# A change to a kernel

A Trainium2 kernel in Tile. Each change is traced through the code before it is run; then its result is given, and at the end why.

## The inputs

From the reference program:

~~~python
D_MODEL = 1024
BATCH = 1
SEQ = 512
DEPTH = 1
MEM_LEN = 256
N_BRANCH = 3
MIX_W = D_MODEL // 2
CONV_K = 3
SB_HEADS = 8
SB_HEAD_DIM = MIX_W // SB_HEADS
SB_BLOCK = 128
RET_HEADS = 4
RET_HEAD_DIM = MIX_W // RET_HEADS
RET_CHUNK = 128
XA_HEADS = 4
XA_HEAD_DIM = D_MODEL // XA_HEADS
D_FF = 4 * D_MODEL
ROPE_BASE = 10000.0
EPS = 1e-6
SPLIT_POINTS = tuple(MIX_W * i for i in range(1, 11))
IN_COLS = 10 * MIX_W + N_BRANCH * D_MODEL
kernel_name = "hybrid_gated_conv_stickbreak_retention_block"
_drawn_inputs = setup_inputs
def setup_inputs(seed: int = 0) -> dict:
    key = jax.random.key(seed)
    ks = jax.random.split(key, 20)
    f32 = jnp.float32
    def nrm(k, shape, scale):
        return jax.random.normal(k, shape, f32) * scale
    return {
        "x": nrm(ks[0], (BATCH, SEQ, D_MODEL), 1.0),
        "mem": nrm(ks[1], (BATCH, MEM_LEN, D_MODEL), 1.0),
        "norm_mix_g": 1.0 + nrm(ks[2], (DEPTH, D_MODEL), 0.02),
        "w_in": nrm(ks[3], (DEPTH, D_MODEL, IN_COLS), D_MODEL ** -0.5),
        "b_gate": nrm(ks[4], (DEPTH, N_BRANCH, D_MODEL), 0.02),
        "conv_w": nrm(ks[5], (DEPTH, CONV_K, MIX_W), CONV_K ** -0.5),
        "conv_b": nrm(ks[6], (DEPTH, MIX_W), 0.02),
        "ret_norm_g": 1.0 + nrm(ks[7], (DEPTH, MIX_W), 0.02),
        "w_branch": nrm(ks[8], (DEPTH, N_BRANCH, MIX_W, D_MODEL), MIX_W ** -0.5),
        "w_o": nrm(ks[9], (DEPTH, D_MODEL, D_MODEL), D_MODEL ** -0.5),
        "norm_xa_g": 1.0 + nrm(ks[10], (DEPTH, D_MODEL), 0.02),
        "norm_mem_g": 1.0 + nrm(ks[11], (DEPTH, D_MODEL), 0.02),
        "w_xq": nrm(ks[12], (DEPTH, D_MODEL, D_MODEL), D_MODEL ** -0.5),
        "w_xkv": nrm(ks[13], (DEPTH, D_MODEL, 2 * D_MODEL), D_MODEL ** -0.5),
        "w_xo": nrm(ks[14], (DEPTH, D_MODEL, D_MODEL), D_MODEL ** -0.5),
        "norm_mlp_g": 1.0 + nrm(ks[15], (DEPTH, D_MODEL), 0.02),
        "w_up": nrm(ks[16], (DEPTH, D_MODEL, D_FF), D_MODEL ** -0.5),
        "w_down": nrm(ks[17], (DEPTH, D_FF, D_MODEL), D_FF ** -0.5),
        "final_g": 1.0 + nrm(ks[18], (D_MODEL,), 0.02),
    }
def setup_inputs(seed=0):
    import zlib
    import numpy as np
    out = dict(_drawn_inputs(seed))
    spreads = {}
    factors = {'b_gate': 8.0,
     'conv_b': 5.815,
     'ret_norm_g': 8.0,
     'norm_xa_g': 8.0,
     'norm_mem_g': 8.0,
     'norm_mlp_g': 9.959,
     'final_g': 8.51}
    for name, (base, spread) in spreads.items():
        noise = np.random.default_rng([zlib.crc32(name.encode()), seed]).standard_normal(out[name].shape)
        drawn = base * np.exp(spread * noise) if base else spread * noise
        out[name] = __import__('jax').numpy.asarray(drawn.astype(out[name].dtype))
    for name, factor in factors.items():
        out[name] = (out[name] * factor).astype(out[name].dtype)
    return out
~~~

## The kernel

This version passes the check below.

~~~python
from contextlib import ExitStack
import numpy as np
import concourse.bass as bass
import concourse.tile as tile
from concourse import mybir
from concourse.masks import make_identity
from concourse._compat import with_exitstack
F32 = mybir.dt.float32
F32R = mybir.dt.float32r
AF = mybir.ActivationFunctionType
ALU = mybir.AluOpType
P = 128
T = 512
D = 1024
KT = D // P
NT = T // P
MEM = 256
W = 512
SBH, SBD = 8, 64
RH, RD = 4, 128
XH, XD = 4, 256
FF = 4096
EPS = 1e-6
CW = 1024
C_BG, C_CW, C_CB, C_RG = 0, 24, 36, 40
C_N = 44
UNITS, SCRS = 31, 12
RAWS, WBUFS, AHEAD = 3, 5, 1
@with_exitstack
def trunk_kernel(ctx: ExitStack, tc: tile.TileContext, x, mem, par, rot, dqd, kdec, g_mix, g_xa, g_mem, g_mlp,
                 g_fin, w_in, w_br, w_o, w_xq, w_xk, w_xv, w_xo, w_up, w_down, out):
    nc = tc.nc
    te, act, dve, pool = nc.tensor, nc.scalar, nc.vector, nc.gpsimd
    const = ctx.enter_context(tc.tile_pool(name="const", bufs=1))
    wpool = ctx.enter_context(tc.tile_pool(name="wpool", bufs=1))
    upool = ctx.enter_context(tc.tile_pool(name="upool", bufs=1))
    spool = ctx.enter_context(tc.tile_pool(name="spool", bufs=1))
    small = ctx.enter_context(tc.tile_pool(name="small", bufs=4))
    psum = ctx.enter_context(tc.tile_pool(name="psum", bufs=4, space=bass.MemoryType.PSUM))
    def unit(name, shape=(P, 2, 512), dt=F32R):
        return upool.tile(list(shape), dt, name=name, tag="u", bufs=UNITS)
    def scr(name, shape=(P, 512), dt=F32):
        return spool.tile(list(shape), dt, name=name, tag="s", bufs=SCRS)
    def mmps(name="mm"):
        return psum.tile([P, 512], F32, name=name, tag="mm", bufs=4)
    def atps(name="at"):
        return psum.tile([P, 512], F32, name=name, tag="at", bufs=4)
    class Split:
        def __init__(self, name, n, cols=512):
            self.per = 1024 // cols
            self.n, self.cols = n, cols
            self.h = [unit(name + "_h", (P, self.per, cols)) for _ in range(n // self.per)]
            self.l = [unit(name + "_l", (P, self.per, cols)) for _ in range(n // self.per)]
        def __call__(self, k):
            return self.h[k // self.per][:, k % self.per, :], self.l[k // self.per][:, k % self.per, :]
        def span(self, k, n, sl):
            assert k % self.per + n <= self.per
            u, o = k // self.per, k % self.per
            return self.h[u][:, o:o + n, sl], self.l[u][:, o:o + n, sl]
    ident = const.tile([P, P], F32, name="ident")
    make_identity(nc, ident)
    half = const.tile([P, 4], F32, name="half")
    pool.memset(half, -0.5)
    ones = const.tile([P, 512], F32, name="ones")
    pool.memset(ones, 1.0)
    prm = const.tile([P, C_N], F32, name="prm")
    kdt = const.tile([P, RH], F32, name="kdt")
    def load_g(g, eng=None):
        g_bc = unit("g_bc", (P, D), F32)
        (eng or act).dma_start(out=g_bc, in_=g.rearrange("(o d) -> o d", o=1).broadcast_to([P, D]))
        return g_bc
    def load_x():
        xs = [unit("x", (P, D), F32) for _ in range(NT)]
        for t in range(NT):
            act.dma_start(out=xs[t], in_=x[t * P:(t + 1) * P, :])
        return xs
    class Stream:
        def __init__(self, keys):
            self.keys = keys
            self.raw, self.parts = {}, {}
            self.nd = self.ns = 0
        def load(self, n):
            while self.nd < min(n, len(self.keys)):
                raw = wpool.tile([P, CW], F32, name="w_raw", bufs=RAWS)
                t, c = self.keys[self.nd]
                nc.sync.dma_start(out=raw, in_=t[c])
                self.raw[self.nd] = raw
                self.nd += 1
        def pump(self, i, ahead):
            while self.ns < min(len(self.keys), i + ahead):
                self.load(self.ns + RAWS)
                raw = self.raw.pop(self.ns)
                wh = wpool.tile([P, CW], F32R, name="w_hi", bufs=WBUFS)
                wl = wpool.tile([P, CW], F32R, name="w_lo", bufs=WBUFS)
                act.copy(out=wh, in_=raw)
                dve.tensor_tensor(out=wl, in0=raw, in1=wh.bitcast(F32), op=ALU.subtract)
                self.parts[self.ns] = (wh, wl)
                self.ns += 1
    plan = []
    def item(fn, *chunks):
        plan.append((chunks, fn))
    def capture(build):
        n = len(plan)
        build()
        got = plan[n:]
        del plan[n:]
        return got
    def run_plan():
        keys, index = [], {}
        for chunks, _ in plan:
            for t, c in chunks:
                k = (t.tensor.name, c)
                if k not in index:
                    index[k] = len(keys)
                    keys.append((t, c))
        st = S["stream"] = Stream(keys)
        done = 0
        for chunks, fn in plan:
            if chunks:
                ids = [index[(t.tensor.name, c)] for t, c in chunks]
                new = max(done, max(ids) + 1)
                st.pump(new, AHEAD)
                done = new
                fn(*[st.parts[i] for i in ids])
            else:
                fn()
        plan.clear()
    def split(hi, lo, src):
        act.copy(out=hi, in_=src)
        dve.tensor_tensor(out=lo, in0=src, in1=hi.bitcast(F32), op=ALU.subtract)
    def split_scaled(hi, lo, src, s):
        act.activation(out=hi, in_=src, func=AF.Copy, scale=s)
        dve.scalar_tensor_tensor(out=lo, in0=src, scalar=s, in1=hi.bitcast(F32),
                                 op0=ALU.mult, op1=ALU.subtract)
    def mm3(ps, lh, ll, rh, rl, first, last):
        te.matmul(ps, lh, rh, start=first, stop=False)
        te.matmul(ps, lh, rl, start=False, stop=False)
        te.matmul(ps, ll, rh, start=False, stop=last)
    def wv(w, a):
        return [t.rearrange("p (a b) -> p a b", a=a) for t in w]
    def proj_t(ps, w, a, sl=slice(None), nk=8, c0=0):
        wh, wl = wv(w, nk)
        for k in range(nk):
            ah, al = a(k)
            mm3(ps, wh[:, k, c0:c0 + P], wl[:, k, c0:c0 + P], ah[:, sl], al[:, sl], k == 0, k == nk - 1)
    def proj_m(ps, ws, a, t, k0, nk):
        for i, w in enumerate(ws):
            wh, wl = wv(w, 2)
            for j in range(2):
                k = k0 + 2 * i + j
                ah, al = a(k)
                sl = slice(t * P, (t + 1) * P)
                mm3(ps, ah[:, sl], al[:, sl], wh[:, j, :], wl[:, j, :], k == 0, k == nk - 1)
    def items_m(src, c0, a, done, nt=NT, tok_outer=False):
        chunks = [(src, c0 + i) for i in range(4)]
        if tok_outer:
            pss = {}
            for t in range(nt):
                def mm(*ws, t=t):
                    pss[t] = mmps()
                    proj_m(pss[t], ws, a(), t, 0, 8)
                item(mm, *chunks)
                item(lambda t=t: done(t, pss[t]))
        else:
            pss = []
            for i in range(4):
                def fn(w, i=i):
                    if i == 0:
                        pss.extend(mmps() for _ in range(nt))
                    for t in range(nt):
                        proj_m(pss[t], [w], a(), t, 2 * i, 8)
                        if i == 3:
                            done(t, pss[t])
                item(fn, chunks[i])
    def rstd_of(ms, n):
        r = small.tile([P, n], F32, name="rstd")
        pool.tensor_tensor(out=r, in0=ms, in1=half[:, :n], op=ALU.pow)
        return r
    def sumsq(src, c, ss, dst):
        cs = slice(c * 512, (c + 1) * 512)
        act.activation(out=dst[:, cs], in_=src[:, cs], func=AF.Square, accum_out=ss[:, c:c + 1])
    def norm_rstd(ss):
        ms = small.tile([P, 1], F32, name="ms")
        dve.scalar_tensor_tensor(out=ms, in0=ss[:, 1:2], scalar=1.0 / D, in1=ss[:, 0:1],
                                 op0=ALU.mult, op1=ALU.add)
        return rstd_of(ms, 1)
    def norm_begin(key, src):
        S["xn", key] = unit("xn", (P, D), F32)
        S["ss", key] = small.tile([P, 2], F32, name="ss", bufs=6)
        ss = S["ss", key]
        sumsq(src, 0, ss, S["xn", key])
        dve.tensor_scalar(out=ss[:, 0:1], in0=ss[:, 0:1], scalar1=1.0 / D, scalar2=EPS,
                          op0=ALU.mult, op1=ALU.add)
    def norm_end(key, src, g_bc):
        xn, ss = S["xn", key], S.pop(("ss", key))
        sumsq(src, 1, ss, xn)
        r = norm_rstd(ss)
        dve.scalar_tensor_tensor(out=xn, in0=src, scalar=r, in1=g_bc, op0=ALU.mult, op1=ALU.mult)
    def norm_T(key, dst, t):
        xn = S.pop(("xn", key))
        for g in range(2):
            ps = atps()
            for k in range(4):
                c = g * 4 + k
                te.transpose(ps[:, k * P:(k + 1) * P], xn[:, c * P:(c + 1) * P], ident)
            pv = ps.rearrange("p (a b) -> p a b", a=4)
            for o in range(0, 4, dst.per):
                hi, lo = dst.span(g * 4 + o, dst.per, slice(t * P, (t + 1) * P))
                split(hi, lo, pv[:, o:o + dst.per, :])
    S = {}
    def first_loads():
        xs = S["xs"] = [unit("x", (P, D), F32) for _ in range(NT)]
        ld = lambda t: nc.sync.dma_start(out=xs[t], in_=x[t * P:(t + 1) * P, :])
        st = S["stream"]
        ld(0)
        S["g"] = load_g(g_mix, nc.sync)
        act.preload_act_table_set("natural_log_exp_and_others")
        st.load(2)
        ld(1)
        st.load(3)
        ld(2)
        ld(3)
        act.dma_start(out=prm, in_=par)
        act.dma_start(out=kdt, in_=kdec)
        S["hT"] = Split("hT", KT)
    def norm_x0(t):
        norm_begin(t, S["xs"][t])
        norm_end(t, S["xs"][t], S["g"])
    hT = lambda: S["hT"]
    item(first_loads)
    item(lambda: norm_x0(0))
    item(lambda: norm_T(0, S["hT"], 0))
    def item_t(fn, src, c, a=hT, sl=slice(None)):
        def go(w):
            ps = mmps()
            proj_t(ps[:, sl], w, a(), sl)
            fn(ps)
        item(go, (src, c))
    sec = lambda i: 4 * i
    def sv_alloc():
        S["v"] = [unit("sb_v", (P, 2, 4, 2 * SBD)) for _ in range(4)]
    def sv_done(t, ps):
        for i in range(2):
            dst = S["v"][2 * i + t // 2][:, t % 2]
            split(dst[:, :, 0:SBD], dst[:, :, SBD:2 * SBD],
                  ps[:, i * 256:(i + 1) * 256].rearrange("p (a d) -> p a d", a=4))
    item(sv_alloc)
    sv = capture(lambda: items_m(w_in, sec(5), hT, sv_done, tok_outer=True))
    for t in range(NT):
        plan.append(sv[2 * t])
        if t < NT - 1:
            item(lambda t=t: norm_x0(t + 1))
        plan.append(sv[2 * t + 1])
        if t < NT - 1:
            item(lambda t=t: norm_T(t + 1, S["hT"], t + 1))
    def sq_done(m):
        def fn(ps):
            q = S["sq", m] = unit("sb_q")
            split_scaled(q[:, 0, :], q[:, 1, :], ps, SBD ** -0.5)
        return fn
    def sk_done(m):
        def fn(ps):
            k = S["sk", m] = unit("sb_k")
            split(k[:, 0, :], k[:, 1, :], ps)
        return fn
    def diag(ap):
        pool.affine_select(out=ap, in_=ap, pattern=[[-1, P]], base=0, channel_multiplier=1,
                           compare_op=ALU.is_gt, fill=0.0)
    def sb_scores(hd, tb):
        hp, e = divmod(hd, 2)
        q, k = S["sq", hp], S["sk", hp]
        rows = slice(64 * e, 64 * e + 64)
        s = (tb + 1) * P
        tsl = slice(tb * P, s)
        z = atps("z")
        mm3(z[:, :s], q[rows, 0, tsl], q[rows, 1, tsl], k[rows, 0, :s], k[rows, 1, :s], True, True)
        e1 = scr("sb_e")
        act.activation(out=e1[:, :s], in_=z[:, :s], func=AF.Abs)
        act.activation(out=e1[:, :s], in_=e1[:, :s], func=AF.Exp, scale=-1.0)
        act.activation(out=e1[:, :s], in_=e1[:, :s], func=AF.Ln, bias=1.0)
        dve.scalar_tensor_tensor(out=e1[:, :s], in0=z[:, :s], scalar=0.0, in1=e1[:, :s],
                                 op0=ALU.max, op1=ALU.add)
        diag(e1[:, tsl])
        suf = scr("sb_suf")
        dve.tensor_tensor_scan(out=suf[:, :s][:, ::-1], data0=ones[:, :s], data1=e1[:, :s][:, ::-1],
                               initial=0.0, op0=ALU.mult, op1=ALU.add)
        dve.tensor_tensor(out=suf[:, :s], in0=z[:, :s], in1=suf[:, :s], op=ALU.subtract)
        act.activation(out=suf[:, :s], in_=suf[:, :s], func=AF.Exp)
        diag(suf[:, tsl])
        S["a", hd, tb] = suf
    def sb_transpose(hd, tb):
        a = S.pop(("a", hd, tb))
        n = tb + 1
        aps = atps("aT")
        for sb in range(n):
            te.transpose(aps[:, sb * P:(sb + 1) * P], a[:, sb * P:(sb + 1) * P], ident)
        src = aps[:, :n * P].rearrange("p (a b) -> p a b", b=P)
        if tb == 0:
            S["aT", hd, 0] = unit("sb_a0", (P, 2, 4, P))
        if tb == 2:
            S["aT", hd, 1] = [unit("sb_a1", (P, 8, P)) for _ in range(2)]
        if tb < 2:
            u = S["aT", hd, 0]
            hi, lo = u[:, 0], u[:, 1]
            o = tb
        else:
            hi, lo = S["aT", hd, 1]
            o = 3 * (tb - 2)
        split(hi[:, o:o + n, :], lo[:, o:o + n, :], src)
    def sb_out(hd, tp):
        if tp == 0:
            S["o", hd] = atps("o")
        o = S["o", hd]
        hl = S.pop(("aT", hd, tp))
        hl = [hl[:, 0], hl[:, 1]] if tp == 0 else hl
        ostart = [0, 1] if tp == 0 else [0, 3]
        nblk = 1 if tp == 0 else 3
        for sb in range(nblk + 1):
            vv = S["v"][2 * (hd // 4) + sb // 2][:, sb % 2, hd % 4, :]
            for i in range(2):
                if sb < nblk:
                    step = ostart[1] - ostart[0]
                    rhs = hl[i][:, sb:sb + step + 1:step, :]
                    dst = o[:, 2 * tp * P:(2 * tp + 2) * P]
                else:
                    rhs = hl[i][:, ostart[1] + sb, :]
                    dst = o[:, (2 * tp + 1) * P:(2 * tp + 2) * P]
                te.matmul(dst, vv, rhs, start=sb == 0 and i == 0, stop=sb == nblk and i == 1,
                          skip_group_check=True)
        if tp == 1:
            hp, e = divmod(hd, 2)
            rows = slice(64 * e, 64 * e + 64)
            if e == 0:
                S["op", hp] = scr("sb_o")
            op = S["op", hp]
            act.copy(out=op[rows, :], in_=o[64:128, :])
            dve.tensor_tensor(out=op[rows, :], in0=o[0:64, :], in1=op[rows, :], op=ALU.add)
            if e == 1:
                u = S["sb", hp] = unit("sb_out")
                split(u[:, 0, :], u[:, 1, :], op)
                del S["op", hp]
            del S["o", hd]
    def branch(name):
        return lambda: (lambda k: (S[name, k][:, 0, :], S[name, k][:, 1, :]))
    def cc_done(m):
        def fn(ps):
            S["cc"] = scr("cv_c")
            act.copy(out=S["cc"], in_=ps)
        return fn
    def ch_done(m):
        def fn(ps):
            u = S["cu"] = scr("cv_u", (P, 514))
            pool.memset(u[:, 0:2], 0.0)
            dve.tensor_tensor(out=u[:, 2:514], in0=ps, in1=S["cc"], op=ALU.mult)
        return fn
    def cb_done(m):
        def fn(ps):
            u, cv = S["cu"], S["cc"]
            w_ = lambda i: prm[:, C_CW + i * 4 + m:C_CW + i * 4 + m + 1]
            dve.tensor_scalar(out=cv, in0=u[:, 0:512], scalar1=w_(0),
                              scalar2=prm[:, C_CB + m:C_CB + m + 1], op0=ALU.mult, op1=ALU.add)
            for i in (1, 2):
                dve.scalar_tensor_tensor(out=cv, in0=u[:, i:i + 512], scalar=w_(i), in1=cv,
                                         op0=ALU.mult, op1=ALU.add)
            dve.tensor_tensor(out=cv, in0=ps, in1=cv, op=ALU.mult)
            o = S["cv", m] = unit("cv_out")
            split(o[:, 0, :], o[:, 1, :], cv)
        return fn
    def ret_tables():
        S["rot"] = unit("rot", (P, 2, 512), F32)
        S["dqd"] = unit("dqd", (P, 2, RH, P), F32)
        act.dma_start(out=S["rot"], in_=rot)
        act.dma_start(out=S["dqd"], in_=dqd)
        S["rv"] = [unit("r_v", (P, 2, 512), F32) for _ in range(2)]
    def rv_done(t, ps):
        act.copy(out=S["rv"][t // 2][:, t % 2, :], in_=ps)
    def rot_done(h, i):
        def fn(ps):
            if i == 0:
                S["rqk", h] = unit("r_qk", (P, 2, 512), F32)
            dst = S["rqk", h][:, i, :]
            sw = scr("r_sw")
            act.copy(out=sw[0:64, :], in_=ps[64:128, :])
            act.copy(out=sw[64:128, :], in_=ps[0:64, :])
            pool.tensor_tensor(out=sw, in0=sw, in1=S["rot"][:, 1, :], op=ALU.mult)
            dve.tensor_tensor(out=dst, in0=ps, in1=S["rot"][:, 0, :], op=ALU.mult)
            dve.tensor_tensor(out=dst, in0=dst, in1=sw, op=ALU.add)
        return fn
    def t_item(fn, s, m):
        item_t(fn, w_in, sec(s) + m)
    t_item(sq_done(0), 3, 0)
    t_item(sk_done(0), 4, 0)
    def sqk(m):
        t_item(sq_done(m), 3, m)
        t_item(sk_done(m), 4, m)
    def conv(m):
        t_item(cc_done(m), 1, m)
        t_item(ch_done(m), 2, m)
        t_item(cb_done(m), 0, m)
    def rqk(h):
        t_item(rot_done(h, 0), 6, h)
        t_item(rot_done(h, 1), 7, h)
    def fillers():
        sqk(1), conv(0), conv(1), conv(2), sqk(2), conv(3)
        item(ret_tables)
        rqk(0), sqk(3), rqk(1), rqk(2), rqk(3)
        items_m(w_in, sec(8), hT, rv_done, tok_outer=True)
    steps = [(hd, tb) for hd in range(SBH) for tb in range(NT)]
    fill = capture(fillers)
    def dec(i, h):
        return S["dqd"][:, i, h:h + 1, :].broadcast_to([P, NT, P])
    v4 = lambda ap: ap.rearrange("p (n i) -> p n i", n=NT)
    gam = [float(1.0 - 2.0 ** (-5.0 - h)) for h in range(RH)]
    def rg_done(h):
        def fn(ps):
            sg = S["sg", h] = scr("r_sg")
            act.activation(out=sg, in_=ps, func=AF.Sigmoid)
            dve.tensor_tensor(out=sg, in0=ps, in1=sg, op=ALU.mult)
        return fn
    def ret_a(h):
        qk = S["rqk", h]
        hs = slice(h * P, (h + 1) * P)
        sc = atps("sc")
        kt_ = atps("kt")
        for n in range(NT):
            sl = slice(n * P, (n + 1) * P)
            te.matmul(sc[:, sl], qk[:, 1, sl], qk[:, 0, sl], start=True, stop=True)
            if n < NT - 1:
                te.transpose(kt_[:, sl], qk[:, 1, sl], ident)
        scT = S["scT", h] = scr("r_sc")
        dve.tensor_tensor(out=v4(scT), in0=v4(sc), in1=dec(0, h), op=ALU.mult)
        kd = scr("r_kd")
        act.activation(out=kd[:, :3 * P], in_=kt_[:, :3 * P], func=AF.Copy, scale=kdt[:, h:h + 1])
        qd = S["qd", h] = scr("r_qd")
        pool.tensor_tensor(out=v4(qd), in0=v4(qk[:, 0, :]), in1=dec(1, h), op=ALU.mult)
        kv = atps("kv")
        for n in range(NT - 1):
            sl = slice(n * P, (n + 1) * P)
            te.matmul(kv[:, sl], kd[:, sl], S["rv"][n // 2][:, n % 2, hs], start=True, stop=True)
        st = S["st", h] = scr("r_st")
        act.copy(out=st[:, 0:P], in_=kv[:, 0:P])
        for n in range(1, NT - 1):
            sl = slice(n * P, (n + 1) * P)
            dve.scalar_tensor_tensor(out=st[:, sl], in0=st[:, (n - 1) * P:n * P], scalar=gam[h] ** P,
                                     in1=kv[:, sl], op0=ALU.mult, op1=ALU.add)
    def ret_b(h):
        hs = slice(h * P, (h + 1) * P)
        o = atps("ro")
        scT, qd, st = S.pop(("scT", h)), S.pop(("qd", h)), S.pop(("st", h))
        for n in range(NT):
            sl = slice(n * P, (n + 1) * P)
            te.matmul(o[:, sl], scT[:, sl], S["rv"][n // 2][:, n % 2, hs], start=True, stop=n == 0)
            if n > 0:
                te.matmul(o[:, sl], qd[:, sl], st[:, (n - 1) * P:n * P], start=False, stop=True)
        mv = small.tile([P, NT, 2], F32, name="r_mv")
        for n in range(NT):
            bs = small.tile([P, 6], F32, name="r_bs")
            dve.bn_stats(out=bs, in_=o[:, n * P:(n + 1) * P])
            dve.bn_aggr(out=mv[:, n, :], in_=bs)
        ve = small.tile([P, NT], F32, name="r_ve")
        dve.tensor_scalar(out=ve, in0=mv[:, :, 1], scalar1=EPS, scalar2=None, op0=ALU.add)
        rs = rstd_of(ve, NT)
        on = S["on", h] = scr("r_on")
        for n in range(NT):
            sl = slice(n * P, (n + 1) * P)
            dve.tensor_scalar(out=on[:, sl], in0=o[:, sl], scalar1=mv[:, n, 0:1],
                              scalar2=rs[:, n:n + 1], op0=ALU.subtract, op1=ALU.mult)
    def ret_c(h):
        on, sg = S.pop(("on", h)), S.pop(("sg", h))
        oT = atps("roT")
        for n in range(NT):
            sl = slice(n * P, (n + 1) * P)
            te.transpose(oT[:, sl], on[:, sl], ident)
        dve.scalar_tensor_tensor(out=sg, in0=oT, scalar=prm[:, C_RG + h:C_RG + h + 1], in1=sg,
                                 op0=ALU.mult, op1=ALU.mult)
        u = S["rt", h] = unit("rt_out")
        split(u[:, 0, :], u[:, 1, :], sg)
    def gates(n, name):
        for d in range(KT):
            def fn(wg, wb, d=d):
                ps = mmps()
                proj_t(ps, wg, hT())
                gt = scr("gt")
                bcol = C_BG + n * KT + d
                act.activation(out=gt, in_=ps, func=AF.Sigmoid, bias=prm[:, bcol:bcol + 1])
                ps2 = mmps()
                proj_t(ps2, wb, branch(name)(), nk=4, c0=(d % 2) * P)
                if n == 0 and d % 2 == 0:
                    S["mg", d // 2] = unit("mg", (P, 2, 512), F32)
                m = S["mg", d // 2][:, d % 2, :]
                if n == 0:
                    dve.tensor_tensor(out=m, in0=ps2, in1=gt, op=ALU.mult)
                else:
                    dve.tensor_tensor(out=gt, in0=ps2, in1=gt, op=ALU.mult)
                    dve.tensor_tensor(out=m, in0=m, in1=gt, op=ALU.add)
                if n == 2:
                    if d == 0:
                        S["mgs"] = Split("mgs", KT)
                    hi, lo = S["mgs"](d)
                    split(hi, lo, m)
            item(fn, (w_in, 40 + n * KT + d), (w_br, n * 4 + d // 2))
    def second():
        for h in range(RH):
            t_item(rg_done(h), 9, h)
        gates(0, "cv")
    g = capture(second)
    nfill = 0
    nafter = 0
    for i in range(len(steps) + 2):
        if i < len(steps):
            item(lambda st=steps[i]: sb_scores(*st))
        else:
            plan.append(g[nafter])
            nafter += 1
        want = min(len(fill), (i + 1) * len(fill) // len(steps) + 1)
        while nfill < want:
            plan.append(fill[nfill])
            nfill += 1
        if 1 <= i <= len(steps):
            item(lambda st=steps[i - 1]: sb_transpose(*st))
        if 2 <= i:
            hd, tb = steps[i - 2]
            if tb % 2 == 1:
                item(lambda hd=hd, tb=tb: sb_out(hd, tb // 2))
    chain = [(ret_a, 0), (ret_a, 1), (ret_b, 0), (ret_b, 1), (ret_c, 0), (ret_a, 2), (ret_c, 1),
             (ret_a, 3), (ret_b, 2), (ret_b, 3), (ret_c, 2), (ret_c, 3)]
    for it, (f, h) in zip(g[nafter:] + [None] * nafter, chain):
        if it:
            plan.append(it)
        item(lambda f=f, h=h: f(h))
    def mem_norm():
        g_bc = load_g(g_mem)
        S["mT"] = Split("mT", KT, MEM)
        for t in range(2):
            m_sb = unit("m_sb", (P, D), F32)
            act.dma_start(out=m_sb, in_=mem[t * P:(t + 1) * P, :])
            norm_begin(t, m_sb)
            norm_end(t, m_sb, g_bc)
            norm_T(t, S["mT"], t)
    gates(1, "sb")
    item(mem_norm)
    gates(2, "rt")
    def add_x(c):
        def done(t, ps):
            dst = S["x"][t][:, c * 512:(c + 1) * 512]
            dve.tensor_tensor(out=dst, in0=ps, in1=dst, op=ALU.add)
        return done
    def reload_x():
        S["x"] = load_x()
    def proj_norm(src, a, g, after):
        items_m(src, 0, a, add_x(0))
        def begin():
            S["g"] = load_g(g)
            S["hT"] = Split("hT", KT)
            for t in range(NT):
                norm_begin(t, S["x"][t])
        item(begin)
        its = capture(lambda: items_m(src, 4, a, add_x(1), tok_outer=True))
        for t in range(NT):
            plan.extend(its[2 * t:2 * t + 2])
            item(lambda t=t: norm_end(t, S["x"][t], S["g"]))
            if t > 0:
                item(lambda t=t: norm_T(t - 1, S["hT"], t - 1))
        after(lambda: item(lambda: norm_T(NT - 1, S["hT"], NT - 1)))
    item(reload_x)
    def xk_alloc():
        S["kT"] = Split("xk", KT, MEM)
        S["xv"] = Split("xv", 2, D)
    item(xk_alloc)
    def xk_done(d):
        def fn(ps):
            hi, lo = S["kT"](d)
            split(hi, lo, ps[:, :MEM])
        return fn
    def xv_done(c):
        def fn(t, ps):
            hi, lo = S["xv"](t)
            cs = slice(c * 512, (c + 1) * 512)
            split(hi[:, cs], lo[:, cs], ps)
        return fn
    def kv_proj(last_T):
        for d in range(KT):
            item_t(xk_done(d), w_xk, d, a=lambda: S["mT"], sl=slice(0, MEM))
            if d == 3:
                last_T()
        items_m(w_xv, 0, lambda: S["mT"], xv_done(0), nt=2)
    proj_norm(w_o, lambda: S["mgs"], g_xa, kv_proj)
    def xq_done(d):
        def fn(ps):
            if d == 0:
                S["xq"] = Split("xq", KT)
            hi, lo = S["xq"](d)
            split_scaled(hi, lo, ps, XD ** -0.5)
        return fn
    def xa_scores(h, tp):
        sc = atps("xsc")
        for i in range(2):
            sl = slice((2 * tp + i) * P, (2 * tp + i + 1) * P)
            for k in range(2):
                d = 2 * h + k
                qh, ql = S["xq"](d)
                mm3(sc[:, i * MEM:(i + 1) * MEM], qh[:, sl], ql[:, sl], *S["kT"](d), k == 0, k == 1)
        nmx = small.tile([P, 2], F32, name="x_mx")
        dve.tensor_reduce(out=nmx, in_=sc.rearrange("p (a b) -> p a b", a=2),
                          axis=mybir.AxisListType.X, op=ALU.max)
        dve.tensor_scalar(out=nmx, in0=nmx, scalar1=-1.0, scalar2=None, op0=ALU.mult)
        p = S["xp", h, tp] = scr("x_p")
        sm = small.tile([P, 2], F32, name="x_sm")
        for i in range(2):
            act.activation(out=p[:, i * MEM:(i + 1) * MEM], in_=sc[:, i * MEM:(i + 1) * MEM],
                           func=AF.Exp, bias=nmx[:, i:i + 1], accum_out=sm[:, i:i + 1])
        dve.reciprocal(out=sm, in_=sm)
        for i in range(2):
            dve.tensor_scalar(out=p[:, i * MEM:(i + 1) * MEM], in0=p[:, i * MEM:(i + 1) * MEM],
                              scalar1=sm[:, i:i + 1], scalar2=None, op0=ALU.mult)
    def xa_transpose(h, tp):
        p = S.pop(("xp", h, tp))
        pp = atps("xpp")
        for i in range(2):
            for k in range(2):
                te.transpose(pp[:, (k * 2 + i) * P:(k * 2 + i + 1) * P],
                             p[:, i * MEM + k * P:i * MEM + (k + 1) * P], ident)
        if tp == 0:
            S["pT", h] = [unit("xpT") for _ in range(2)]
        hi, lo = S["pT", h]
        sl = slice(tp * 2 * P, (tp + 1) * 2 * P)
        split(hi[:, :, sl], lo[:, :, sl], pp.rearrange("p (a b) -> p a b", a=2))
    def xa_out(h):
        if h == 0:
            S["xo"] = Split("xo", KT)
        ph, pl = S.pop(("pT", h))
        for d in (2 * h, 2 * h + 1):
            ps = mmps()
            cs = slice(d * P, (d + 1) * P)
            for m in range(2):
                vh, vl = S["xv"](m)
                mm3(ps, vh[:, cs], vl[:, cs], ph[:, m, :], pl[:, m, :], m == 0, m == 1)
            hi, lo = S["xo"](d)
            split(hi, lo, ps)
    xv1 = capture(lambda: items_m(w_xv, 4, lambda: S["mT"], xv_done(1), nt=2))
    for i in range(KT + 4):
        if i < KT:
            item_t(xq_done(i), w_xq, i)
        else:
            plan.append(xv1[i - KT])
        h, tp = divmod(i - 2, 2)
        if 0 <= h < XH:
            item(lambda h=h, tp=tp: xa_scores(h, tp))
        h, tp = divmod(i - 3, 2)
        if 0 <= h < XH:
            item(lambda h=h, tp=tp: xa_transpose(h, tp))
            if tp == 1 and h < 2:
                item(lambda h=h: xa_out(h))
    item(lambda: xa_out(2))
    item(lambda: xa_out(3))
    def up_done(d):
        def fn(ps):
            if d == 0:
                S["u"] = Split("u", KT)
            r = scr("relu")
            act.activation(out=r, in_=ps, func=AF.Relu)
            dve.tensor_tensor(out=r, in0=r, in1=r, op=ALU.mult)
            hi, lo = S["u"](d)
            split(hi, lo, r)
        return fn
    def first_up(last_T):
        n, pss = 4, {}
        for half_ in range(2):
            for d in range(n):
                def go(w, d=d, half_=half_):
                    if half_ == 0:
                        pss[d] = mmps()
                    sl = slice(256 * half_, 256 * half_ + 256)
                    proj_t(pss[d][:, sl], w, hT(), sl)
                    if half_ == 1:
                        up_done(d)(pss[d])
                item(go, (w_up, d))
                if half_ == 0 and d == 1:
                    last_T()
        for d in range(n, KT):
            item_t(up_done(d), w_up, d)
    proj_norm(w_xo, lambda: S["xo"], g_mlp, first_up)
    for r in range(4):
        if r > 0:
            for d in range(KT):
                item_t(up_done(d), w_up, KT * r + d)
        items_m(w_down, 8 * r, lambda: S["u"], add_x(0))
        if r < 3:
            items_m(w_down, 8 * r + 4, lambda: S["u"], add_x(1))
    def final_begin():
        S["g"] = load_g(g_fin)
        for t in range(NT):
            norm_begin(t, S["x"][t])
    def final(t):
        y, ss = S["xn", t], S["ss", t]
        sumsq(S["x"][t], 1, ss, y)
        r = norm_rstd(ss)
        for c, eng in ((0, nc.sync), (1, act)):
            cs = slice(c * 512, (c + 1) * 512)
            dve.scalar_tensor_tensor(out=y[:, cs], in0=S["x"][t][:, cs], scalar=r, in1=S["g"][:, cs],
                                     op0=ALU.mult, op1=ALU.mult)
            eng.dma_start(out=out[t * P:(t + 1) * P, cs], in_=y[:, cs])
    item(final_begin)
    its = capture(lambda: items_m(w_down, 28, lambda: S["u"], add_x(1), tok_outer=True))
    for t in range(NT):
        plan.extend(its[2 * t:2 * t + 2])
        item(lambda t=t: final(t))
    run_plan()
def _tables():
    f = np.float32
    pos = np.arange(T, dtype=f)
    inv = (f(10000.0) ** (-np.arange(0, RD, 2, dtype=f) / f(RD))).astype(f)
    ang = (pos[:, None] * inv[None, :]).astype(f).astype(np.float64)
    cos, sin = np.cos(ang).T, np.sin(ang).T
    lg = np.log1p(-np.exp2(-5.0 - np.arange(RH)))
    i = np.arange(P, dtype=np.float64)
    scale = RD ** -0.5
    rel = i[None, :] - i[:, None]
    rot, dqd, kd = np.zeros((P, 2, T)), np.zeros((P, 2, RH, P)), np.zeros((P, RH))
    rot[:, 0] = np.concatenate([cos, cos], 0)
    rot[:, 1] = np.concatenate([-sin, sin], 0)
    for h in range(RH):
        dqd[:, 0, h] = np.where(rel >= 0, np.exp(np.maximum(rel, 0) * lg[h]), 0) * scale
        dqd[:, 1, h] = np.exp((i + 1) * lg[h])[None, :]
        kd[:, h] = np.exp((P - 1 - i) * lg[h]) * scale
    return rot.astype(f), dqd.astype(f), kd.astype(f)
def _pack_t(w):
    n = w.shape[1]
    return w.reshape(KT, P, n // P, P).transpose(2, 1, 0, 3).reshape(n // P, P, CW)
def _pack_m(w):
    k, n = w.shape
    return w.reshape(k // 256, 2, P, n // 512, 512).transpose(3, 0, 2, 1, 4).reshape(-1, P, CW)
def _pack_b(w):
    n = w.shape[1]
    return w.reshape(4, P, n // 256, 256).transpose(2, 1, 0, 3).reshape(n // 256, P, CW)
def _lay_out(i):
    a = {k: np.asarray(v) for k, v in i.items()}
    w_in = a["w_in"][0]
    secs = [(_pack_m if s in (5, 8) else _pack_t)(w_in[:, s * W:(s + 1) * W]) for s in range(10)]
    col = lambda v: v.reshape(-1, P).T
    par = np.concatenate([col(a["b_gate"][0]), col(a["conv_w"][0]), col(a["conv_b"][0]),
                          col(a["ret_norm_g"][0])], axis=1)
    rot, dqd, kdec = _tables()
    xkv = a["w_xkv"][0]
    return {
        "x": a["x"][0],
        "mem": a["mem"][0],
        "par": par,
        "rot": rot,
        "dqd": dqd,
        "kdec": kdec,
        "g_mix": a["norm_mix_g"][0], "g_xa": a["norm_xa_g"][0], "g_mem": a["norm_mem_g"][0],
        "g_mlp": a["norm_mlp_g"][0], "g_fin": a["final_g"],
        "w_in": np.concatenate(secs + [_pack_t(w_in[:, 10 * W:])], axis=0),
        "w_br": np.concatenate([_pack_b(a["w_branch"][0, n]) for n in range(3)], axis=0),
        "w_o": _pack_m(a["w_o"][0]),
        "w_xq": _pack_t(a["w_xq"][0]),
        "w_xk": _pack_t(xkv[:, :D]),
        "w_xv": _pack_m(xkv[:, D:]),
        "w_xo": _pack_m(a["w_xo"][0]),
        "w_up": _pack_t(a["w_up"][0]),
        "w_down": np.concatenate([_pack_m(a["w_down"][0, r * D:(r + 1) * D]) for r in range(4)], axis=0),
    }
_INS = ["x", "mem", "par", "rot", "dqd", "kdec", "g_mix", "g_xa", "g_mem", "g_mlp", "g_fin", "w_in", "w_br", "w_o",
        "w_xq", "w_xk", "w_xv", "w_xo", "w_up", "w_down"]
_OUTS = [((T, D), "float32")]
def kernel(**inputs):
    import concourse.bacc as _bacc
    from concourse.bass_utils import run_bass_kernel_spmd as _run
    laid = _lay_out(inputs)
    nc = _bacc.Bacc("TRN2", target_bir_lowering=False, num_devices=1)
    arrays, args = {}, []
    for name in _INS:
        a = np.ascontiguousarray(laid[name])
        arrays[f"in_{name}_dram"] = a
        args.append(nc.dram_tensor(f"in_{name}_dram", a.shape, mybir.dt.from_np(a.dtype), kind="ExternalInput").ap())
    for i, (shape, dtype) in enumerate(_OUTS):
        dt = mybir.dt.from_np(np.dtype(dtype))
        args.append(nc.dram_tensor(f"out_{i}_dram", shape, dt, kind="ExternalOutput").ap())
    with tile.TileContext(nc, schedule_with_timeline_sim=True) as tc:
        trunk_kernel(tc, *args)
    r = _run(nc, [arrays], core_ids=[0])
    return r.results[0]["out_0_dram"].reshape(1, T, D)
~~~

## The check

Each version is built for the chip and then run in the instruction-level simulator with its race detector on. The run must end, and the outputs must be finite and agree with the reference within bounds. A version can fail by a data race, a semaphore race, a deadlock, NaN or inf, wrong values, a read of memory that it has not written, or a refusal by the build. The simulator fills memory that was never written with NaN and refuses most reads of bytes that still belong to an earlier tile. Tile gives a tile its slot at its first write; tiles of one tag take their slots in the order in which the code first writes them, while other ready work may be reordered; a deadlock over slots is found when the kernel is built.

## Change 1, to the kernel above

~~~diff
--- before.py
+++ after.py
@@ -24,11 +24,12 @@
 CW = 1024
 C_BG, C_CW, C_CB, C_RG = 0, 24, 36, 40
 C_N = 44
-UNITS, SCRS = 31, 12
-RAWS, WBUFS, AHEAD = 3, 5, 1
+UNITS, SCRS = 28, 10
+RAWS, WBUFS, AHEAD = 3, 6, 2
+G7 = 1
 @with_exitstack
 def trunk_kernel(ctx: ExitStack, tc: tile.TileContext, x, mem, par, rot, dqd, kdec, g_mix, g_xa, g_mem, g_mlp,
-                 g_fin, w_in, w_br, w_o, w_xq, w_xk, w_xv, w_xo, w_up, w_down, out):
+                 g_fin, w_in, w_gate, w_br, w_o, w_xq, w_xk, w_xv, w_xo, w_up, w_down, out):
     nc = tc.nc
     te, act, dve, pool = nc.tensor, nc.scalar, nc.vector, nc.gpsimd
     const = ctx.enter_context(tc.tile_pool(name="const", bufs=1))
@@ -74,27 +75,69 @@
         for t in range(NT):
             act.dma_start(out=xs[t], in_=x[t * P:(t + 1) * P, :])
         return xs
+    def parts_of(src):
+        wh = wpool.tile([P, CW], F32R, name="w_hi", bufs=WBUFS)
+        wl = wpool.tile([P, CW], F32R, name="w_lo", bufs=WBUFS)
+        n = src.shape[1]
+        act.copy(out=wh[:, :n], in_=src)
+        dve.tensor_tensor(out=wl[:, :n], in0=src, in1=wh[:, :n].bitcast(F32), op=ALU.subtract)
+        return wh, wl
+    class Plain:
+        def __init__(self, t, c):
+            self.loads = [(t, c)]
+            self.steps = [lambda raw: parts_of(raw[0])]
+            self.parts = []
+        def get(self):
+            return self.parts[0]
+    class Seven:
+        def __init__(self, t, c):
+            self.loads = [(t, c), (t, c + 1)]
+            self.steps = [self.s0, self.s1, self.s2, self.s3]
+            self.parts = []
+        def combo(self, a0, a1, b0, b1):
+            x = wpool.tile([P, CW], F32, name="w_mix", bufs=2)
+            dve.tensor_tensor(out=x[:, :512], in0=a0, in1=a1, op=ALU.subtract)
+            dve.tensor_tensor(out=x[:, 512:], in0=b0, in1=x[:, :512] if b1 is None else b1, op=ALU.subtract)
+            return x
+        def s0(self, raw):
+            return parts_of(raw[0][:, :512])
+        def s1(self, raw):
+            ra, rb = raw
+            self.x1 = self.combo(ra[:, 512:], ra[:, :512], rb[:, :512], ra[:, 512:])
+            return parts_of(self.x1)
+        def s2(self, raw):
+            rb = raw[1]
+            return parts_of(self.combo(rb[:, :512], self.x1[:, :512], rb[:, 512:], None))
+        def s3(self, raw):
+            return parts_of(raw[1])
+        def get(self):
+            where = dict(B11=(0, 0), T1=(1, 0), T3=(1, 1), T2=(2, 0), T4=(2, 1), B22=(3, 0), B21=(3, 1))
+            return {n: [w[:, o * 512:(o + 1) * 512].rearrange("p (a b) -> p a b", a=4) for w in self.parts[i]]
+                    for n, (i, o) in where.items()}
     class Stream:
-        def __init__(self, keys):
-            self.keys = keys
-            self.raw, self.parts = {}, {}
+        def __init__(self, entries):
+            self.loads = [l for e in entries for l in e.loads]
+            self.steps, first = [], 0
+            for e in entries:
+                e.first = first
+                for i, st in enumerate(e.steps):
+                    self.steps.append((e, st, first + (len(e.loads) if i else 1)))
+                first += len(e.loads)
+                e.last = len(self.steps)
+            self.raw = {}
             self.nd = self.ns = 0
         def load(self, n):
-            while self.nd < min(n, len(self.keys)):
+            while self.nd < min(n, len(self.loads)):
                 raw = wpool.tile([P, CW], F32, name="w_raw", bufs=RAWS)
-                t, c = self.keys[self.nd]
+                t, c = self.loads[self.nd]
                 nc.sync.dma_start(out=raw, in_=t[c])
                 self.raw[self.nd] = raw
                 self.nd += 1
-        def pump(self, i, ahead):
-            while self.ns < min(len(self.keys), i + ahead):
-                self.load(self.ns + RAWS)
-                raw = self.raw.pop(self.ns)
-                wh = wpool.tile([P, CW], F32R, name="w_hi", bufs=WBUFS)
-                wl = wpool.tile([P, CW], F32R, name="w_lo", bufs=WBUFS)
-                act.copy(out=wh, in_=raw)
-                dve.tensor_tensor(out=wl, in0=raw, in1=wh.bitcast(F32), op=ALU.subtract)
-                self.parts[self.ns] = (wh, wl)
+        def pump(self, n):
+            while self.ns < min(len(self.steps), n):
+                e, fn, need = self.steps[self.ns]
+                self.load(max(need, e.first + RAWS))
+                e.parts.append(fn([self.raw[e.first + i] for i in range(len(e.loads)) if e.first + i in self.raw]))
                 self.ns += 1
     plan = []
     def item(fn, *chunks):
@@ -106,24 +149,21 @@
         del plan[n:]
         return got
     def run_plan():
-        keys, index = [], {}
+        entries, index = [], {}
         for chunks, _ in plan:
-            for t, c in chunks:
+            for kind, t, c in chunks:
                 k = (t.tensor.name, c)
                 if k not in index:
-                    index[k] = len(keys)
-                    keys.append((t, c))
-        st = S["stream"] = Stream(keys)
+                    index[k] = kind(t, c)
+                    entries.append(index[k])
+        st = S["stream"] = Stream(entries)
         done = 0
         for chunks, fn in plan:
-            if chunks:
-                ids = [index[(t.tensor.name, c)] for t, c in chunks]
-                new = max(done, max(ids) + 1)
-                st.pump(new, AHEAD)
-                done = new
-                fn(*[st.parts[i] for i in ids])
-            else:
-                fn()
+            es = [index[(t.tensor.name, c)] for _, t, c in chunks]
+            if es:
+                done = max([done] + [e.last for e in es])
+                st.pump(done + AHEAD)
+            fn(*[e.get() for e in es])
         plan.clear()
     def split(hi, lo, src):
         act.copy(out=hi, in_=src)
@@ -143,6 +183,56 @@
         for k in range(nk):
             ah, al = a(k)
             mm3(ps, wh[:, k, c0:c0 + P], wl[:, k, c0:c0 + P], ah[:, sl], al[:, sl], k == 0, k == nk - 1)
+    def mixes(a):
+        def block(k0, t0):
+            return [[half_[:, t0:t0 + 256] for half_ in a(k0 + k)] for k in range(4)]
+        names = ("S1", "S2", "S3", "S4")
+        parts = {n: (unit("mix_h", (P, 4, 256)), unit("mix_l", (P, 4, 256))) for n in names}
+        for g in range(2):
+            def whole(k0, t0):
+                x = scr("mix", (P, 2, 256))
+                hi, lo = a.span(k0 + 2 * g, 2, slice(t0, t0 + 256))
+                dve.tensor_tensor(out=x, in0=hi.bitcast(F32), in1=lo.bitcast(F32), op=ALU.add)
+                return x
+            def mix(n, out, x, y, op):
+                dve.tensor_tensor(out=out, in0=x, in1=y, op=op)
+                h, l = parts[n]
+                split(h[:, 2 * g:2 * g + 2, :], l[:, 2 * g:2 * g + 2, :], out)
+            a11, a21 = whole(0, 0), whole(0, 256)
+            mix("S3", scr("mix", (P, 2, 256)), a11, a21, ALU.subtract)
+            mix("S1", a21, a21, whole(4, 256), ALU.add)
+            mix("S2", a11, a21, a11, ALU.subtract)
+            a12 = whole(4, 0)
+            mix("S4", a12, a12, a11, ALU.subtract)
+        out = {n: [(h[:, k, :], l[:, k, :]) for k in range(4)] for n, (h, l) in parts.items()}
+        out.update(A11=block(0, 0), A12=block(4, 0), A22=block(4, 256))
+        return out
+    def seven(b, a):
+        def prod(ps, an, bn, first):
+            bh, bl = b[bn]
+            for k in range(4):
+                ah, al = a[an][k]
+                for i, (x, y) in enumerate(((bh, ah), (bh, al), (bl, ah))):
+                    te.matmul(ps[:, :256], x[:, k, :], y, start=first and k == 0 and i == 0,
+                              stop=k == 3 and i == 2, skip_group_check=True)
+        p1, p2, p3 = mmps("p1"), mmps("p2"), atps("p3")
+        s, u, y1, y2 = scr("sv_s"), scr("sv_u"), scr("sv_1"), scr("sv_2")
+        lo, hi = slice(0, 256), slice(256, 512)
+        prod(p1, "A11", "B11", True)
+        act.copy(out=s[:, lo], in_=p1[:, lo])
+        prod(p3, "S1", "T1", True)
+        act.copy(out=s[:, hi], in_=p3[:, lo])
+        prod(p1, "S2", "T2", False)
+        act.copy(out=u[:, lo], in_=p1[:, lo])
+        prod(p2, "A12", "B21", True)
+        dve.tensor_tensor(out=y1[:, lo], in0=p2[:, lo], in1=s[:, lo], op=ALU.add)
+        prod(p1, "S3", "T3", False)
+        act.copy(out=u[:, hi], in_=p1[:, lo])
+        dve.tensor_tensor(out=y2[:, hi], in0=s[:, hi], in1=u[:, hi], op=ALU.add)
+        prod(p3, "S4", "B22", False)
+        dve.tensor_tensor(out=y2[:, lo], in0=p3[:, lo], in1=u[:, lo], op=ALU.add)
+        prod(p1, "A22", "T4", False)
+        return y1, p1, y2
     def proj_m(ps, ws, a, t, k0, nk):
         for i, w in enumerate(ws):
             wh, wl = wv(w, 2)
@@ -152,7 +242,7 @@
                 sl = slice(t * P, (t + 1) * P)
                 mm3(ps, ah[:, sl], al[:, sl], wh[:, j, :], wl[:, j, :], k == 0, k == nk - 1)
     def items_m(src, c0, a, done, nt=NT, tok_outer=False):
-        chunks = [(src, c0 + i) for i in range(4)]
+        chunks = [(Plain, src, c0 + i) for i in range(4)]
         if tok_outer:
             pss = {}
             for t in range(nt):
@@ -235,7 +325,7 @@
             ps = mmps()
             proj_t(ps[:, sl], w, a(), sl)
             fn(ps)
-        item(go, (src, c))
+        item(go, (Plain, src, c))
     sec = lambda i: 4 * i
     def sv_alloc():
         S["v"] = [unit("sb_v", (P, 2, 4, 2 * SBD)) for _ in range(4)]
@@ -475,6 +565,20 @@
                                  op0=ALU.mult, op1=ALU.mult)
         u = S["rt", h] = unit("rt_out")
         split(u[:, 0, :], u[:, 1, :], sg)
+    def gated(n, d, ps2, gt):
+        if n == 0 and d % 2 == 0:
+            S["mg", d // 2] = unit("mg", (P, 2, 512), F32)
+        m = S["mg", d // 2][:, d % 2, :]
+        if n == 0:
+            dve.tensor_tensor(out=m, in0=ps2, in1=gt, op=ALU.mult)
+        else:
+            dve.tensor_tensor(out=gt, in0=ps2, in1=gt, op=ALU.mult)
+            dve.tensor_tensor(out=m, in0=m, in1=gt, op=ALU.add)
+        if n == 2:
+            if d % 2 == 0:
+                S["mgs", d // 2] = [unit("mgs") for _ in range(2)]
+            hi, lo = S["mgs", d // 2]
+            split(hi[:, d % 2, :], lo[:, d % 2, :], m)
     def gates(n, name):
         for d in range(KT):
             def fn(wg, wb, d=d):
@@ -485,20 +589,24 @@
                 act.activation(out=gt, in_=ps, func=AF.Sigmoid, bias=prm[:, bcol:bcol + 1])
                 ps2 = mmps()
                 proj_t(ps2, wb, branch(name)(), nk=4, c0=(d % 2) * P)
-                if n == 0 and d % 2 == 0:
-                    S["mg", d // 2] = unit("mg", (P, 2, 512), F32)
-                m = S["mg", d // 2][:, d % 2, :]
-                if n == 0:
-                    dve.tensor_tensor(out=m, in0=ps2, in1=gt, op=ALU.mult)
-                else:
-                    dve.tensor_tensor(out=gt, in0=ps2, in1=gt, op=ALU.mult)
-                    dve.tensor_tensor(out=m, in0=m, in1=gt, op=ALU.add)
-                if n == 2:
-                    if d == 0:
-                        S["mgs"] = Split("mgs", KT)
-                    hi, lo = S["mgs"](d)
-                    split(hi, lo, m)
-            item(fn, (w_in, 40 + n * KT + d), (w_br, n * 4 + d // 2))
+                gated(n, d, ps2, gt)
+            item(fn, (Plain, w_in, 40 + n * KT + d), (Plain, w_br, n * 4 + d // 2))
+    def gates7(n, name):
+        for q in range(KT // 2):
+            def fn(wg, wb, q=q):
+                y1, p1, y2 = seven(wg, S["mix"])
+                for e, y in enumerate((y1, y2)):
+                    d = 2 * q + e
+                    b = prm[:, C_BG + n * KT + d:C_BG + n * KT + d + 1]
+                    if e == 0:
+                        act.activation(out=y[:, 256:], in_=p1[:, :256], func=AF.Sigmoid, bias=b)
+                        act.activation(out=y[:, :256], in_=y[:, :256], func=AF.Sigmoid, bias=b)
+                    else:
+                        act.activation(out=y, in_=y, func=AF.Sigmoid, bias=b)
+                    ps2 = atps()
+                    proj_t(ps2, wb, branch(name)(), nk=4, c0=e * P)
+                    gated(n, d, ps2, y)
+            item(fn, (Seven, w_gate, (n - G7) * KT + 2 * q), (Plain, w_br, n * 4 + q))
     def second():
         for h in range(RH):
             t_item(rg_done(h), 9, h)
@@ -537,9 +645,11 @@
             norm_begin(t, m_sb)
             norm_end(t, m_sb, g_bc)
             norm_T(t, S["mT"], t)
-    gates(1, "sb")
-    item(mem_norm)
-    gates(2, "rt")
+    def make_mix():
+        S["mix"] = mixes(S["hT"])
+    item(make_mix)
+    for n, name in ((1, "sb"), (2, "rt")):
+        (gates7 if n >= G7 else gates)(n, name)
     def add_x(c):
         def done(t, ps):
             dst = S["x"][t][:, c * 512:(c + 1) * 512]
@@ -584,7 +694,9 @@
             if d == 3:
                 last_T()
         items_m(w_xv, 0, lambda: S["mT"], xv_done(0), nt=2)
-    proj_norm(w_o, lambda: S["mgs"], g_xa, kv_proj)
+    item(mem_norm)
+    mgs = lambda k: [t[:, k % 2, :] for t in S["mgs", k // 2]]
+    proj_norm(w_o, lambda: mgs, g_xa, kv_proj)
     def xq_done(d):
         def fn(ps):
             if d == 0:
@@ -674,7 +786,7 @@
                     proj_t(pss[d][:, sl], w, hT(), sl)
                     if half_ == 1:
                         up_done(d)(pss[d])
-                item(go, (w_up, d))
+                item(go, (Plain, w_up, d))
                 if half_ == 0 and d == 1:
                     last_T()
         for d in range(n, KT):
@@ -727,6 +839,11 @@
 def _pack_t(w):
     n = w.shape[1]
     return w.reshape(KT, P, n // P, P).transpose(2, 1, 0, 3).reshape(n // P, P, CW)
+def _pack_s(w):
+    n = w.shape[1]
+    b = w.reshape(2, 4, P, n // 256, 2, P).transpose(3, 0, 4, 2, 1, 5).reshape(n // 256, 2, 2, P, 512)
+    c = np.stack([b[:, 0, 0], b[:, 0, 1], b[:, 1, 1], b[:, 1, 0]], axis=1)
+    return c.reshape(n // 256, 2, 2, P, 512).transpose(0, 1, 3, 2, 4).reshape(-1, P, CW)
 def _pack_m(w):
     k, n = w.shape
     return w.reshape(k // 256, 2, P, n // 512, 512).transpose(3, 0, 2, 1, 4).reshape(-1, P, CW)
@@ -751,7 +868,8 @@
         "kdec": kdec,
         "g_mix": a["norm_mix_g"][0], "g_xa": a["norm_xa_g"][0], "g_mem": a["norm_mem_g"][0],
         "g_mlp": a["norm_mlp_g"][0], "g_fin": a["final_g"],
-        "w_in": np.concatenate(secs + [_pack_t(w_in[:, 10 * W:])], axis=0),
+        "w_in": np.concatenate(secs + [_pack_t(w_in[:, 10 * W:10 * W + G7 * D])], axis=0),
+        "w_gate": _pack_s(w_in[:, 10 * W + G7 * D:]),
         "w_br": np.concatenate([_pack_b(a["w_branch"][0, n]) for n in range(3)], axis=0),
         "w_o": _pack_m(a["w_o"][0]),
         "w_xq": _pack_t(a["w_xq"][0]),
@@ -761,7 +879,7 @@
         "w_up": _pack_t(a["w_up"][0]),
         "w_down": np.concatenate([_pack_m(a["w_down"][0, r * D:(r + 1) * D]) for r in range(4)], axis=0),
     }
-_INS = ["x", "mem", "par", "rot", "dqd", "kdec", "g_mix", "g_xa", "g_mem", "g_mlp", "g_fin", "w_in", "w_br", "w_o",
+_INS = ["x", "mem", "par", "rot", "dqd", "kdec", "g_mix", "g_xa", "g_mem", "g_mlp", "g_fin", "w_in", "w_gate", "w_br", "w_o",
         "w_xq", "w_xk", "w_xv", "w_xo", "w_up", "w_down"]
 _OUTS = [((T, D), "float32")]
 def kernel(**inputs):
~~~

### Trace

1. Hunks in order.
- Constants: `UNITS` 31→28, `SCRS` 12→10, `WBUFS` 5→6, `AHEAD` 1→2, and a new argument `w_gate`.
- `parts_of`, `Plain`, `Seven`: new tag `w_mix` (2 slots of 4096 B), and weight parts made in steps.
- `Stream`/`run_plan`: counting by steps, with raws no longer popped.
- `mixes`: 8 units and 5 scratches per trip. `seven`: PSUM `p1`, `p2` (tag mm), `p3` (tag at), 4 scratches.
- `gated`, `gates7`: `mgs` in pairs of units.
- `mem_norm` moves behind `xk_alloc`. `_pack_s` is new. `w_in` is cut to 48 chunks.

2. Does SBUF still fit? Units: -3·4096 = -12288 B. Scratch: -2·2080 = -4160 B. Weights: +2·4096 for hi/lo and +2·4096 for `w_mix` = +16384 B. The sum is -64 B against code that fits, so space is no issue.

3. Packing. `_pack_s` gives `b[:, kh, mh]`, stacked B11, B12, B22, B21, then two per chunk: chunk 0 = [B11|B12], chunk 1 = [B22|B21], each half `[P, 4·128]`. 2048 columns give 8 blocks, 16 chunks. `(n - G7) * KT + 2 * q` runs 0..6 for n=1 and 8..14 for n=2, with c+1 ≤ 15. Plain gates use 40..47 of 48. In bounds.

4. Weight sums. s1: x[:512] = B12−B11 = T1, x[512:] = B22−B12 = T3. s2: x[:512] = B22−T1 = T2; the second half is `in0=b0` = B21 minus T2. That is the usual T4 negated, so it must be added later. s3 gives B22, B21. The `where` table matches: T1 (1,0), T3 (1,1), T2 (2,0), T4 (2,1), B22 (3,0), B21 (3,1). s0 writes only `wh[:, :512]`; is its upper half read? Only `B11=(0, 0)` points there, so it is not.

5. Activation sums. `whole(k0, t0)`: A11=(0,0), A21=(0,256), A22=(4,256), A12=(4,0). S3 = A11−A21 is taken before overwriting. `a21` becomes A21+A22 = S1; `a11` becomes S1−A11 = S2; `a12` becomes A12−S2 = S4. `span(k0+2g, 2)` starts even with `per` 2, so its assertion holds. Each g writes `2g:2g+2`; both trips cover all 4 k rows.

6. `seven`. p1=P1, s_lo=P1; p3=P5, s_hi=P5; p1+=S2·T2 gives U2, u_lo; p2=A12·B21, y1_lo=C11. p1+=S3·T3 gives U3, u_hi; y2_hi=P5+U3=C22. p3+=S4·B22, y2_lo=P5+P3+U2=C12. p1+=A22·(B21−T2)=C21. `gates7` places p1 in `y[:, 256:]` of e=0. Every half of y1 and y2 is written before the sigmoid reads it. Bias column `n*KT+d` with d=2q+e matches the block's channels.

7. Do later products lose the partial sum? `start` is true only when `first and k == 0 and i == 0`. As the Trainium skill's PSUM page says, a matmul without the first flag adds where the written bit is set, and the end flag changes nothing. The bank belongs to one tile, so no other start clears it; Tile orders the engine reads against the following PE writes in that bank. Each DVE add has at most one PSUM input. No GpSimd operand is in PSUM.

8. Stream. `ra, rb = raw` in s1 needs both raws: step s0 already loads `e.first + RAWS` = first+3. Raw first+2 takes the slot of first−1, whose readers are earlier steps. For the following Plain, the load to f+3 needs the Seven's two raws free; s0..s3 precede it. The initial `st.load(2)`, `st.load(3)` still work. `done` uses `e.last`, so `get()` sees four parts.

9. Weight slots: a `gates7` item pumps 4+1+2 = 7 parts with 6 slots. Cycle? The seventh waits for part 0, whose readers are the B11 matmuls; those need only part 0, hT and p1. The eighth, written with next item's s1, waits for the next freed part. Matmuls do not depend on either, so ready work passes. Token-outer items and `first_up` need 4+2 = 6. `w_mix`: a third mix waits for x1, read last by s2 of the earlier Seven. No cycle.

10. Units, stick-breaking phase. i=21: hT 8, v 2, cv 4, tables 2, rqk 3, sb 2, sq/sk 4, a1 2, a0 1 = 28. i=27, even counting `rot` still: 26 + a0 + a1(2) = 29; the low part waits for a0, freed by `sb_out(6,0)`, which needs no unit. i=29: rv[1] and a0 wait for a1 of head 6, whose matmuls write an `o` already held. Open-ended waits do not arise.

11. Units, gates. At `make_mix`: hT 8, sb 4, rt 4, mg 4, mix 8 = 28. n=2, q=3: before `gated`, 8+8+4+1+6 = 27; two mgs make 29, but the last `seven` matmuls have then finished with hT and mix, so slots come free.

12. Units, `proj_norm(w_o)` at `norm_T(0)`: mgs 8, x 4, mT 4, g 1, xn 4 = 21, plus hT 8 = 29. The eighth hT unit is written after the g=1 transposes, the last readers of xn 0, so 28 suffices. kT and xv are first written after mgs are read out.

13. Units, cross attention. i=4: x 4, mT 4, hT 8, kT 4, xv 4, xq 2, pT 2 = 28; `xq` d=4 needs two. pT is freed by `xa_out(0)`'s matmuls into two mm banks (xq 1 + 2 ≤ 4), no unit needed. Then xo waits for xq pair 1 and kT's first units, freed by `xa_scores(1,1)`, which needs at-PSUM, scratch and `small` tiles but no unit. Tight, but without a cycle. The later MLP has x 4, hT 8, u 8, and the next u replaces the old one.

14. Scratch. Retention: sg 4, three tiles of head 0, then scT, kd, qd of head 1 = 10; st waits for kd, read by the kv matmuls before it. gate 0's `gt` waits for `ret_b(0)`'s matmuls, which need an at bank alone. `ret_a(3)` stays within 10. `mixes` has at most 5, `seven` 4.

15. Moved `mem_norm`: mT is written before `kv_proj` reads it. Its keys 0 and 1 are popped before `begin` reuses them. `mgs(k)` returns the pair written by `gated` for k//2 and k%2.

16. Weighing: the algebra closes, including the negated T4. Accuracy loses a little to added sums in fp32 with hi/lo splits kept, softened by the sigmoid. The riskiest spot is the 28-unit pool at i=4 of cross attention, closed by `xa_out(0)` reading pT into free mm banks. The forecast is a pass, with a build-time slot deadlock as the residual risk.

Verdict before the run: it passes the check (chance of passing: 80 in 100).

### Result

The version passed the check.

## Why change 1 passed

A near version deadlocked:

~~~text
DeadlockException: Deadlock detected!
Tile mix_3138 (needed by I-3139, InstTensorTensor from kernel.py::197) is waiting for a slot of tag 'u' of pool 'upool' (bufs=28); all of that tag's slots are held by hT_h_103, hT_h_104, hT_h_105, hT_h_106, hT_l_107, hT_l_108, hT_l_109, hT_l_110, mg_2553, mg_2714, mg_2847, mg_2980, mix_3129, mix_3135, mix_h_3116, mix_h_3125, mix_h_3131, mix_l_3117, mix_l_3126, mix_l_3132, rt_out_2722, rt_out_2855, rt_out_3096, rt_out_3105, sb_out_1064, sb_out_1556, sb_out_2069, sb_out_2384.
[cut]
~~~

From that version to this one:

~~~diff
--- before.py
+++ after.py
@@ -187,22 +187,24 @@
         def block(k0, t0):
             return [[half_[:, t0:t0 + 256] for half_ in a(k0 + k)] for k in range(4)]
-        def whole(k0, t0):
-            x = unit("mix", (P, 4, 256), F32)
-            for g in range(2):
+        names = ("S1", "S2", "S3", "S4")
+        parts = {n: (unit("mix_h", (P, 4, 256)), unit("mix_l", (P, 4, 256))) for n in names}
+        for g in range(2):
+            def whole(k0, t0):
+                x = scr("mix", (P, 2, 256))
                 hi, lo = a.span(k0 + 2 * g, 2, slice(t0, t0 + 256))
-                dve.tensor_tensor(out=x[:, 2 * g:2 * g + 2, :], in0=hi.bitcast(F32), in1=lo.bitcast(F32), op=ALU.add)
-            return x
-        def mix(x, y, op):
-            z = unit("mix", (P, 4, 256), F32)
-            dve.tensor_tensor(out=z, in0=x, in1=y, op=op)
-            h, l = unit("mix_h", (P, 4, 256)), unit("mix_l", (P, 4, 256))
-            split(h, l, z)
-            return z, [(h[:, k, :], l[:, k, :]) for k in range(4)]
-        out = dict(A11=block(0, 0), A12=block(4, 0), A22=block(4, 256))
-        a11, a21 = whole(0, 0), whole(0, 256)
-        _, out["S3"] = mix(a11, a21, ALU.subtract)
-        s1, out["S1"] = mix(a21, whole(4, 256), ALU.add)
-        s2, out["S2"] = mix(s1, a11, ALU.subtract)
-        _, out["S4"] = mix(whole(4, 0), s2, ALU.subtract)
+                dve.tensor_tensor(out=x, in0=hi.bitcast(F32), in1=lo.bitcast(F32), op=ALU.add)
+                return x
+            def mix(n, out, x, y, op):
+                dve.tensor_tensor(out=out, in0=x, in1=y, op=op)
+                h, l = parts[n]
+                split(h[:, 2 * g:2 * g + 2, :], l[:, 2 * g:2 * g + 2, :], out)
+            a11, a21 = whole(0, 0), whole(0, 256)
+            mix("S3", scr("mix", (P, 2, 256)), a11, a21, ALU.subtract)
+            mix("S1", a21, a21, whole(4, 256), ALU.add)
+            mix("S2", a11, a21, a11, ALU.subtract)
+            a12 = whole(4, 0)
+            mix("S4", a12, a12, a11, ALU.subtract)
+        out = {n: [(h[:, k, :], l[:, k, :]) for k in range(4)] for n, (h, l) in parts.items()}
+        out.update(A11=block(0, 0), A12=block(4, 0), A22=block(4, 256))
         return out
     def seven(b, a):
~~~

The place where the near version broke is `make_mix`. The 'u' pool has 28 slots, and 20 are already tied up: hT 8, sb_out 4, rt_out 4, mg 4. All are read later. The four h/l pairs in `parts` take 8 more, exactly 28. The full-precision temporaries must therefore not come from 'u'. `x = scr("mix", (P, 2, 256))` puts them in tag 's', half a block per trip of `for g in range(2)`. In-place outputs such as `mix("S1", a21, a21, whole(4, 256), ALU.add)` limit a trip to five of the 10 scratch slots.

The near version used `unit("mix", (P, 4, 256), F32)` for sums and for every `z`. The message lists the same 20, six mix_h/mix_l tiles (three finished pairs), mix_3129 and mix_3135: 28. The numbers run in code order: mix_3129 comes just before the third pair and mix_3135 just after it, so the waiting mix_3138 is the `z` of S4. Its two inputs are then the listed mixes, s2 and `whole(4, 0)`, which cannot be freed until that very subtraction has read them. The 26 others are read only by gate work, which follows and needs S4 or comes later still. That is a cycle.

The deciding rule comes from the stated Tile behaviour and the message: a slot is taken at the first write and must be freed by readers that can still run. The build found the cycle, so no near program reached a chip.

The trace in hindsight. The forecast was right. Step 11 decided it: 8+4+4+4+8 = 28 at `make_mix`, with step 14 placing at most 5 mixes in scratch. Step 16 ranked cross attention as riskiest, while the near run broke at `make_mix`.

Step 9, "a `gates7` item pumps 4+1+2 = 7 parts": it adds 5, because two were pumped ahead; 7 is the number wanted alive. Step 9, "The eighth, written with next item's s1": that s1 is the seventh, and the eighth is its s2.

Step 10, "rv[1] and a0 wait for a1": rot is dead after `rqk(3)`, so at i=29 the count before them is 25 + a1 2 = 27. rv[1] is the 28th and only a0 waits.

The pass settles the doubts about a slot deadlock and about accuracy on these inputs.

To carry over. When a change adds precomputed operands to a nearly full slot pool, add up the long-lived tiles at that point, then check that each temporary still finds a slot beside them and its inputs, or one that can come free before the temporary is written; if not, take the temporary from another tag.
